# A change to a kernel

A Trainium2 kernel in Tile. Each change is traced through the code before it is run; then its result is given, and at the end why.

## The inputs

From the reference program:

~~~python
D_MODEL = 1024
BATCH = 1
SEQ = 256
DEPTH = 2
CTX_LEN = 256
GRID_W = 64
N_MIXERS = 2
D_FF = 4 * D_MODEL
S5_GROUP_CH = 16
S5_GROUPS = D_MODEL // S5_GROUP_CH
S5_STATE = 64
S5_DT_MIN = 1e-3
S5_DT_MAX = 1e-1
GDN_KEY_HEADS = 8
GDN_VALUE_HEADS = 16
GDN_HEAD_DIM = 128
GDN_QK_DIM = GDN_KEY_HEADS * GDN_HEAD_DIM
GDN_V_DIM = GDN_VALUE_HEADS * GDN_HEAD_DIM
GDN_CHUNK = 64
GDN_CONV = 5
GDN_IN_DIM = 2 * GDN_QK_DIM + 2 * GDN_V_DIM + 4 * GDN_VALUE_HEADS
N_S5_LAYERS = (DEPTH + 1) // 2
N_GDN_LAYERS = DEPTH // 2
NORM_EPS = 1e-6
kernel_name = 'hybrid_s5_gated_deltanet_dit'
~~~

The reference program's inputs, by name, type and shape:

~~~text
x: float32 [1, 256, 1024]
c: float32 [1, 1024]
ctx: float32 [1, 256, 1024]
c_ctx: float32 [1024]
ada_w: float32 [2, 1024, 6144]
ada_b: float32 [2, 6144]
norm1_w: float32 [2, 1024]
norm2_w: float32 [2, 1024]
mlp_w1: float32 [2, 1024, 4096]
mlp_w2: float32 [2, 4096, 1024]
s5_lam_re: float32 [1, 2, 64, 64]
s5_lam_im: float32 [1, 2, 64, 64]
s5_log_dt: float32 [1, 2, 64]
s5_b_re: float32 [1, 2, 64, 64, 16]
s5_b_im: float32 [1, 2, 64, 64, 16]
s5_c_re: float32 [1, 2, 64, 16, 64]
s5_c_im: float32 [1, 2, 64, 16, 64]
s5_d: float32 [1, 1024]
s5_w_glu: float32 [1, 1024, 2048]
gdn_w_in: float32 [1, 1024, 6208]
gdn_conv_w: float32 [1, 5, 4096]
gdn_a_log: float32 [1, 2, 16]
gdn_dt_bias: float32 [1, 2, 16]
gdn_onorm_w: float32 [1, 128]
gdn_w_out: float32 [1, 2048, 1024]
final_norm_w: float32 [1024]
~~~

## The kernel

This version passes the check below. Parts that the changes do not touch are left out, as marked.

~~~python
from contextlib import ExitStack
import numpy as np
import concourse.bass as bass
import concourse.tile as tile
from concourse import mybir
from concourse._compat import with_exitstack
F32 = mybir.dt.float32
F32R = mybir.dt.float32r
F16 = mybir.dt.float16
BF16 = mybir.dt.bfloat16
AF = mybir.ActivationFunctionType
OP = mybir.AluOpType
# ... lines 13 to 18 left out
        self.slots = {}
        self.slot = {}
# ... lines 21 to 150 left out
        self.gen, self.prio, self.after, self.eng = gen, prio, [a for a in after if a], eng
        self.end, self.ready, self.gate = None, 0.0, None
        self.held = False
def drive(clock, tasks, grain=0.25, until=None):
    live = [t for t in tasks if t.end is None]
    while live and not (until and all(t.end is not None for t in until)):
# ... lines 157 to 249 left out
    live = [[x[2] if len(x) > 2 else 0, x[1], x[0]] for x in gens]
    live = [[s * n, n, g] for s, n, g in live]
# ... lines 252 to 263 left out
class K:
    def __init__(self, ctx, tc, ins, outs):
        self.tc, self.nc, self.I, self.O = tc, Timed(tc), ins, outs
# ... lines 267 to 274 left out
        self.naux = 0
# ... lines 276 to 279 left out
    def bank(self, name, tag="bank", **kw):
        return self.ps.tile([128, 512], F32, name=name, tag=tag, **kw)
    def pin(self, ins):
        return self.tc.keep_in_program_order(ins)
# ... lines 284 to 316 left out
    def ada(self, l, b, pool):
        nc = self.nc
        acc = self.bank(f"ada{l}{b}", "ada", bufs=1)
# ... lines 320 to 342 left out
        tp = self.bank(f"adat{l}{b}", "aux", bufs=self.naux) if self.naux else self.bank(f"adat{l}{b}")
# ... lines 344 to 494 left out
    def s5_we(self, b):
# ... lines 496 to 498 left out
        eb = self.ebx[b] = self.bank("ebx", "hold", bufs=2)[:, 0:256].rearrange("p (k l d g) -> p k l d g", k=2, l=8, d=2)
# ... lines 500 to 516 left out
    def s5_in(self, b):
        nc = self.nc
        for d in range(2):
            Sin = []
            for q in range(2):
                yield from self.Sslots.take()
                tp = self.bank("sint")
# ... lines 524 to 533 left out
            xp = self.bank("xin")
# ... lines 535 to 571 left out
    def s5_k(self, p, late):
# ... lines 573 to 576 left out
        for e in range(2):
            b = 2 * p + e
            Vv, W0, C0 = self.Vt[b], self.W0[b], self.C0[b]
            sp = self.bank("strip")
# ... lines 581 to 603 left out
        for e in range(2):
            b = 2 * p + e
            yp = self.bank("yl")
# ... lines 607 to 642 left out
    def s5_u(self, pool):
# ... lines 644 to 653 left out
        mp = self.bank("mod5")
# ... lines 655 to 681 left out
    def s5_out(self, b, s):
# ... lines 683 to 689 left out
        yp = self.bank("yp", "hold", bufs=2)
# ... lines 691 to 743 left out
class K2(K):
    def wsplit(self, src, shape, eng):
        nc = self.nc
        raw = self.wraw.tile([128, 1024], F32, name="wraw", tag="wraw")
# ... lines 748 to 759 left out
    def gate_bcast(self, l, vec, streams, scale, gates, name, tag=None, pool=None):
        nc = self.nc
        b, h = divmod(vec, 2)
        row = (pool or gates).tile([128, 512], F32, name=name + "r", **(dict(tag="Hs" if pool is self.late else "hf", bufs=2) if pool else {}))
        nc.sync.dma_start(row, self.arow[l, b])
        out = {}
        for s in streams:
            sel = (C_SELX, C_SELC)[s]
            g = out[s] = gates.tile([128, 1024], F32, name=f"{name}{s}", **(dict(tag=name) if pool else {}))
            for jj in range(2):
                j = 2 * h + jj
                ps = self.bank("gb", tag or "aux", bufs=self.naux) if tag or self.naux else self.bank("gb")
# ... lines 772 to 785 left out
    def norm_tile(self, pool, xt, l, vec, sc, s, hh, hl, t):
# ... lines 787 to 794 left out
        for half in range(2):
            tp = self.bank("ntp", "aux", bufs=self.naux)
# ... lines 797 to 807 left out
            o = [h[:, t // 2, 4 * half:4 * half + 4, cs] for h in (hh, hl)]
# ... lines 809 to 813 left out
            raw = self.wraw.tile([128, 1024], F32, name="wraw", tag="wraw")
# ... lines 815 to 848 left out
    def glu(self, s, pool):
# ... lines 850 to 852 left out
        for cg in range(4):
            ps = [self.bank("glu") for _ in range(2)]
# ... lines 855 to 876 left out
    def mlp(self, pool, hh, hl, xr, gate, order, done):
# ... lines 878 to 881 left out
        def second(g, h1):
            h1h, h1l = h1
            ws = self.stream.get(4)
            for t in order:
                for dh in range(2):
                    ps = self.bank("w2")
# ... lines 888 to 899 left out
        for g in range(8):
# ... lines 901 to 904 left out
            def first(ft, s):
                if ft not in banks:
                    banks[ft] = self.bank("w1")
                fs = slice(ft * 128, ft * 128 + 128)
                o = banks[ft] if s is None else banks[ft][:, 256 * s:256 * s + 256]
                for dt in range(8):
                    wh, wl = ws[dt // 2]
                    self.mm3(o, wh[:, dt % 2, fs], wl[:, dt % 2, fs], self.cols(hh, dt, s), self.cols(hl, dt, s), dt == 0, dt == 7)
# ... lines 913 to 942 left out
def s5_phase(ctx, k):
    nc = k.nc
    with ExitStack() as cs:
# ... lines 946 to 956 left out
        def ecs(b):
            p = k.bank("ecx")[:, 0:256]
# ... lines 959 to 969 left out
        VD = ()
        NV = 7
        we, ws, ins, V, Kk, outs = [], [], [], {}, {}, []
        k.early = E = k.pool(ce, "early", 1)
        k.ada_init(mid)
        lam = E.tile([128, 3, 64], F32, name="lam")
        nc.sync.dma_start(lam, k.I["lam"])
        nc.sync.dma_start(k.consts, k.I["consts"])
        ld = k.ada_load(0, 0, room)
        next(ld)
        k.sel = E.tile([128, 2, 320], F32, name="sel")
        nc.sync.dma_start(k.sel, k.I["sel"].rearrange("p a b c -> p a (b c)"))
        k.s5_wload(0)
        k.s5_vload(0, mid)
        nc.sync.dma_start(k.vecs, k.I["vecs"])
        s5d = mid.tile([128, 16], F32, name="s5d")
        nc.sync.dma_start(s5d, k.I["s5d"])
        for _ in range(3):
            next(ld)
        xg = k.s5_xn()
        for _ in range(8):
            next(xg)
        nc.gpsimd.memset(k.nsg[0:64], 1.0)
        nc.gpsimd.memset(k.nsg[64:128], -1.0)
        nc.gpsimd.tensor_tensor(k.dm, k.consts[:, C_MD:C_MD + 16].unsqueeze(1).to_broadcast([128, 16, 16]),
                                s5d.unsqueeze(2).to_broadcast([128, 16, 16]), op=OP.mult)
        k.s5_powers(lam)
        more = [(0, 1), (0, 2)]
        lds = T(seq(ld, *(k.ada_load(l, b) for l, b in more)), 0, [], "sync")
        a0 = T(k.ada(0, 0, mid), 0, [], "tensor")
        a1 = T(seq(*(k.ada(l, b, mid) for l, b in more)), 9, [a0], "tensor")
        xn = T(xg, 1, [], "vector")
        u = T(k.s5_u(mid), 2, [a0, xn], "vector")
        for b in range(8):
            we.append(T(k.s5_we(b), 2, we[-1:], "tensor"))
            ws.append(T(k.s5_w(b), 3, ws[-1:] + we[-1:], "vector"))
            ins.append(T(k.s5_in(b), 4, [ws[b], u] + ins[-2:-1], "tensor"))
        Ec = []
        for b in range(8):
            Ec.append(T(ecs(b), 1, Ec[-1:] + [V.get(b - 3)], "tensor"))
            if b >= NV:
                break
            V[b] = T(vgen(b), 5, [V.get(b - 1 - (b - 1 in VD)), Ec[b]], "gpsimd")
        k.Kslots = Slots(0)
        for p in range(NV // 2):
            Kk[p] = T(k.s5_k(p, mid), 7, [V[2 * p + 1], u, ws[2 * p + 1]], "tensor")
        rest = drive(k.clock, [lds, a0, a1, xn, u] + we + ws + ins + Ec + list(V.values()) + list(Kk.values()), until=ins + Ec)
        ce.close()
        k.late = k.pool(cs, "late", 1, reuse_waits="tile")
        k.yT = k.late.tile([128, 8, 512], F32, name="yT")
        k.ktp = k.pool(ck, "kt", 1, side="right", reuse_waits="tile")
        k.Kslots.free = NKT
        scan = [T(k.s5_scan(0, 31), 0, [], "vector"), T(k.s5_scan(31, 63), 0, [], "vector")]
        scan[0].after += ins
        scan[1].after = [scan[0]]
        for b in range(NV, 8):
            V[b] = T(vgen(b), 5, [V.get(b - 1 if b not in VD and b - 1 not in VD else b - 2), Ec[b]] if b not in VD else [Ec[b]], "vector" if b in VD else "gpsimd")
        for p in range(NV // 2, 4):
            Kk[p] = T(k.s5_k(p, mid), 2, [V[2 * p + 1]], "tensor")
        for b in range(8):
            outs.append(T(k.s5_out(b, 0), 1, [Kk[b // 2], scan[0]] + outs[-1:], "tensor"))
        rest = drive(k.clock, rest + scan + [V[b] for b in range(NV, 8)] + [Kk[p] for p in range(NV // 2, 4)] + outs,
                     until=outs + [a1, lds])
        ck.close()
        res = k.pool(ctx, "res", 1, side="right", reuse_waits="tile")
        xr = [res.tile([128, 1024], F32, name=f"xr{t}") for t in range(4)]
        for t in range(4):
            nc.sync.dma_start(xr[t], k.I["ctx" if t < 2 else "x"][t % 2 * 128:t % 2 * 128 + 128])
        cg = ctx.enter_context(ExitStack())
        k.glu_init(k.pool(cg, "glu", 1, side="right", reuse_waits="tile"), xr)
        blocks = [(k.I["w_glu"][cg, t], (2, 512)) for s in range(2) for cg in range(4) for t in range(4)]
        ld, sp = T(k.w_load(blocks), 0, [], "sync"), T(k.w_split(blocks), 0, [], "scalar")
        ys = [[], []]
        for b in range(8):
            ys[0].append(T(k.y_split(0, b), 0, [], "scalar"))
        for b in range(8):
            outs.append(T(k.s5_out(b, 1), 1, [Kk[b // 2], scan[1]] + outs[-1:], "tensor"))
            ys[1].append(T(k.y_split(1, b), 0, [outs[-1]], "scalar"))
        glu = T(k.glu(0, k.late), 4, [], "tensor")
        rest = drive(k.clock, rest + outs + ys[0] + ys[1] + [glu, ld, sp], until=ys[1] + [glu])
# ... lines 1050 to 1056 stand in the diff
    p = np.arange(128) % 64
    J, I = p[:, None], np.arange(64)[None, :]
    for d in range(2):
        c[:, M_INC + 64 * d:M_INC + 64 * d + 64] = np.where((I >= J, I <= J)[d], 0.0, NEG)
        a, b = (J, I) if d == 0 else (I, J)
        c[:, M_U + 64 * d:M_U + 64 * d + 64] = (I == J) | ((a % 2 == 0) & (b == a + 1))
        i, j = (J, I) if d == 0 else (I, J)
        for n, s in enumerate((2, 4, 8, 16, 32)):
            m = (i // (2 * s) == j // (2 * s)) & (i % (2 * s) >= s) & (j % (2 * s) < s)
            o = M_A + 64 * (5 * d + n)
            c[:, o:o + 64] = m | (I == J)
    c[:, M_ID:M_ID + 64] = I == J
    c[:, M_OFF:M_OFF + 64] = -1.0 * (I != J)
    r = np.arange(128)
    c[:, M_G] = np.where(r % 32 >= 16, 0.0, np.where(r < 64, -1.0, 1.0))
    c[:, M_G + 1] = (r % 32 < 16) & (r >= 64)
    return c
def host_layout2(i):
    out = host_weights(i)
    out["consts2"] = np.ascontiguousarray(host_consts2(), dtype=np.float32)
    return out
class K3(K2):
    def gdn_init(self, pool):
        nc, V, G = self.nc, self.nc.vector, self.nc.gpsimd
        P = self.g = pool
        c2 = self.c2 = P.tile([128, NCONST2], F32, name="c2")
        nc.sync.dma_start(c2, self.I["consts2"])
        self.cw = P.tile([128, 32, 5], F32, name="cw")
        nc.sync.dma_start(self.cw, self.I["conv"])
        self.onh = P.tile([128, 1], F32, name="on")
        nc.sync.dma_start(self.onh, self.I["onorm"])
        self.pp, self.npp = [], 0
        for n in range(2):
            t = P.tile([128, 524], F32, name=f"pp{n}")
            self.pin(G.memset(t, 0.0))
            self.pp.append(t)
        self.id16 = P.tile([128, 64], F16, name="id16")
        self.pin(G.tensor_copy(self.id16, c2[:, M_ID:M_ID + 64]))
        self.idm2 = P.tile([128, 128], F16, name="idm2")
        self.pin(G.tensor_scalar(self.idm2, self.ident, -2.0, None, op0=OP.mult))
        self.id1k = P.tile([128, 64], F32, name="id1k")
        self.pin(G.tensor_scalar(self.id1k, c2[:, M_ID:M_ID + 64], 1024.0, None, op0=OP.mult))
        V.tensor_scalar(self.cw, self.cw, 0.5, None, op0=OP.mult)
        V.tensor_scalar(self.onh, self.onh, 0.5, None, op0=OP.mult)
        self.nb, self.lo = [], []
        for n in range(2):
            for L, name in ((self.nb, "nb"), (self.lo, "lo")):
                L.append(P.tile([128, 8, 128], F16, name=f"{name}{n}"))
        self.cb = [self.bank(f"c{n}", f"c{n}", bufs=1) for n in range(NCH)]
        self.nhi, self.loeng = NHI, (G, V)
        self.wslot, self.hslot, self.wq = Slots(4), Slots(NHI), []
        self.pslot, self.cslot, self.fslot = Slots(NPR), Slots(2), Slots(2)
        self.oslot = [Slots(1) for _ in range(NCH)]
        self.v2 = []
        for x in range(NCH):
            self.v2.append([P.tile([128, 2, 128], F32, name=f"v2{x}{n}") for n in range(2)])
    def swapped(self, x, h, d, n):
        v = x[h, 1, d]
        ms = x.ap[1][0]
        return bass.AP(tensor=v.tensor, offset=v.offset, ap=[list(v.ap[0]), [2 * ms, 2], [-ms, 2], [1, n]])
    def gdn_gates(self, tmp, o):
        nc, V, G = self.nc, self.nc.vector, self.nc.gpsimd
        P, c2 = self.g, self.c2
        gc = tmp.tile([128, 2], F32, name="gc")
        nc.sync.dma_start(gc, self.I["gcol"])
        ps = o.pop("ps")
        room = iter(("ub0", "ub1", "ub0", "ub1", "ub0", "ub1", "N", "N"))
        def t():
            tag = next(room)
            return self.gw.tile([128, 512], F32, name="gt", tag=tag, bufs=2 if tag == "N" else NRB)
        gs, gm = c2[:, M_G:M_G + 1], c2[:, M_G + 1:M_G + 2]
        s, a, e = t(), t(), t()
        V.tensor_scalar(s, ps, gs, gc[:, 0:1], op0=OP.mult, op1=OP.add)
        self.pslot.give()
        V.scalar_tensor_tensor(a, s, -1.0, s, op0=OP.mult, op1=OP.max)
        nc.scalar.activation(e, a, AF.Exp, scale=-1.0)
        yield
        z, z2 = t(), t()
        q, r = a, t()
        V.tensor_scalar(z, e, 2.0, None, op0=OP.add)
        V.reciprocal(z, z)
        V.tensor_tensor(z, z, e, op=OP.mult)
        V.tensor_tensor(z2, z, z, op=OP.mult)
        yield
        V.tensor_scalar(r, z2, 2.0 / 15, None, op0=OP.mult)
        for k in (13, 11, 9, 7, 5, 3):
            V.scalar_tensor_tensor(r, r, 2.0 / k, z2, op0=OP.add, op1=OP.mult)
        yield
# ... lines 1145 to 1151 stand in the diff
        V.tensor_tensor(co, gs, ea, op=OP.subtract)
        lg = e
        V.tensor_scalar(lg, q, co, None, op0=OP.mult)
        GR = z2
        V.tensor_copy(GR[0:64], lg[0:64])
        m = z
        for d in range(2):
            r = slice(64 + 32 * d, 96 + 32 * d)
            G.memset(m[r], 1.0)
            G.memset(m[r, (0 if d == 0 else 63):512:64], 0.0)
            f = lambda x: x[r] if d == 0 else bass.AP(tensor=x.tensor, offset=x[r].offset + 511, ap=[list(x[r].ap[0]), [-1, 512]])
            V.tensor_tensor_scan(f(GR), f(m), f(lg), 0.0, op0=OP.mult, op1=OP.add)
        self.grd = self.dram.tile([2, 16, 512], F32, name="grd")
        for d in range(2):
            for h2 in range(2):
                r = 64 + 32 * d + h2
                dst = bass.AP(tensor=self.grd.tensor, offset=self.grd.offset + 8192 * d + 64 * h2, ap=[[1024, 8], [128, 8], [1, 64]])
                nc.sync.dma_start(dst, GR[r:r + 16:2].rearrange("p (c i) -> p c i", i=64))
        yield
        tp = self.tr("gtp")
        for b in range(4):
            nc.tensor.transpose(tp[:, b * 128:b * 128 + 128], GR[:, b * 128:b * 128 + 128], self.ident)
        lp = self.tr("glp")
        for k in range(8):
            for d in range(2):
                c = k if d == 0 else (3 - k if k < 4 else 11 - k)
                last = c * 64 + (63 if d == 0 else 0)
                o = k * 32 + d * 16
                nc.tensor.matmul(lp[:, o:o + 16], GR[64:128, last:last + 1].to_broadcast([64, 128]),
                                 self.ident[64:128, 64 + 32 * d:64 + 32 * d + 16], start=(k == 0 and d == 0), stop=(k == 7 and d == 1),
                                 skip_group_check=True)
        gt = t().rearrange("p (a b c d) -> p a b c d", a=4, b=2, c=2)
        V.tensor_copy(gt.rearrange("p a b c d -> p (a b c d)"), tp)
        gl = t()[:, 0:256].rearrange("p (a b c) -> p a b c", a=8, b=2)
        V.tensor_copy(gl.rearrange("p a b c -> p (a b c)"), lp[:, 0:256])
        self.gp = P.tile([128, 4, 2, 16], F32, name="gpn")
        V.tensor_tensor(self.gp, gt[:, :, 1, :, 0:16], gt[:, :, 0, :, 0:16], op=OP.subtract)
        self.egl = P.tile([128, 8, 2, 16], F32, name="egl")
        nc.scalar.activation(self.egl, gl, AF.Exp)
        gn = tmp.tile([128, 4, 2, 16], F32, name="gn")
        V.tensor_copy(gn, gt[:, :, 1, :, 0:16])
        self.egs = P.tile([128, 4, 2, 16], F32, name="egs")
        self.vsc = P.tile([128, 4, 2, 16], F32, name="vsc")
        pr = lambda x: x.rearrange("p (a b) h -> p a b h", a=2)
        glv = gl.rearrange("p (k e) d h -> p k e d h", e=2)
        for par in range(2):
            h = slice(64 * par, 64 * par + 64)
            for eo in range(2):
                d = eo ^ par
                src = lambda x: self.swapped(x, h, 1, 16) if d else pr(x[h, :, 0])
                V.tensor_copy(pr(self.egs[h, :, eo]), src(gn))
                V.tensor_tensor(pr(self.vsc[h, :, eo]), pr(glv[h, :, eo, d]), src(self.gp), op=OP.subtract)
        nc.scalar.activation(self.egs, self.egs, AF.Exp)
        nc.scalar.activation(self.vsc, self.vsc, AF.Exp)
        self.egs = self.egs.rearrange("p a b h -> p (a b) h")
        self.neg = P.tile([128, 8, 16], F32, name="neg")
        G.tensor_scalar(self.neg, self.egs, -1.0, None, op0=OP.mult)
        self.vsc = self.vsc.rearrange("p a b h -> p (a b) h")
        yield
    def gdn_proj(self, streams, out):
        while not self.wq:
            yield HOLD
        wh, wl = self.wq.pop(0)
        yield from self.pslot.take()
        ps = self.bank("proj", "pr", bufs=NPR)
        for n, s in enumerate(streams):
            o = ps if s is None else ps[:, 256 * s:256 * s + 256] if len(streams) > 1 else ps[:, 0:256]
            for dt in range(8):
                self.mm3(o, wh[:, dt], wl[:, dt], self.cols(self.hh, dt, s), self.cols(self.hl, dt, s), dt == 0, dt == 7)
                if dt == 7 and n == len(streams) - 1:
                    self.hslot.give()
                if dt % 2:
                    yield
        out["ps"] = ps
    def conv_silu(self, st, ct, lat_only, out):
        nc, V = self.nc, self.nc.vector
        yield from self.cslot.take()
        ps = st.pop("ps")
        pp = self.pp[self.npp % 2]
        self.npp += 1
# ... lines 1232 to 1257 left out
    def tr(self, name):
        return self.bank(name, "t", bufs=NT)
    def post_qk(self, p, q, st, ps):
# ... lines 1261 to 1269 left out
        tp = self.tr("kp")
        for b in range(nb):
            nc.tensor.transpose(tp[:, b * 128:b * 128 + 128], fc[:, b * 128:b * 128 + 128], self.ident)
        kn = st[name + "n"] = W.tile([128, nb, 128], F32, name=name + "n", bufs=1 if q else NQK)
# ... lines 1274 to 1290 left out
        tp = self.tr("kTp")
        for b in range(nb):
            nc.tensor.transpose(self.placed(tp[:, b // 2 * 256:b // 2 * 256 + 256], b % 2), kn[:, b], self.ident)
        kt = st[name + "t"] = W.tile([128, 2 * nb, 64], F32, name=name + "t", bufs=NQK)
        nc.scalar.copy(kt.rearrange("p a b -> p (a b)"), tp[:, 0:nb * 128])
        yield
    def prep_kk(self, p, st):
# ... lines 1298 to 1300 left out
        kk = self.tr("kk")
# ... lines 1302 to 1314 left out
    def post_v(self, p, h2, st, ps):
# ... lines 1316 to 1320 left out
        vs = st["vs", h2] = W.tile([128, 4, 128], F32, name=f"vs{h2}", bufs=NRB)
        t = self.tr("vt")
# ... lines 1323 to 1336 left out
    def gdn_t(self, p, d, st):
        nc, V, G = self.nc, self.nc.vector, self.nc.gpsimd
        W, c2 = self.gw, self.c2
        tb = lambda name: self.bank(name, f"t{d}", bufs=1)
# ... lines 1341 to 1352 left out
        nc.scalar.activation(X, X, AF.Exp)
# ... lines 1354 to 1358 left out
        ibd = st["ibd", d] = W.tile([128, 2, 2, 64], F32, name=f"ibd{d}", bufs=NRB)
# ... lines 1360 to 1410 left out
        u = W.tile([128, 512], F32, name=f"ub{d}", bufs=NRB)
# ... lines 1412 to 1414 left out
    def gdn_chain(self, p, h2, st):
# ... lines 1416 to 1418 left out
        x = (2 * p + h2) % NCH
# ... lines 1420 to 1426 left out
        for n in range(8):
            cs = (n, 3 - n if n < 4 else 11 - n)
            rows = [slice(64 * (c % 2), 64 * (c % 2) + 64) for c in cs]
            ms, lat = MS[n], n >= 4
            if S is None:
                r0 = vs[:, ms]
            else:
                for d in range(2):
                    mm(ks[rows[d]], kt[:, cs[d]], S[:, d])
                r0 = new("r0", [128, 128])
                V.scalar_tensor_tensor(r0, ks, col(self.neg, n), vs[:, ms], op0=OP.mult, op1=OP.add)
                if lat:
                    for d in range(2):
                        mm(qs[rows[d]], qt[:, cs[d] - 4], S[:, d])
                yield
            for d in range(2):
                mm(vp[rows[d]], st["ub", d][rows[d], cs[d] // 2, h2], r0[rows[d]])
            if n < 7:
                v2 = self.v2[x][n % 2]
                for d in range(2):
                    nc.scalar.activation(v2[rows[d], d], vp[rows[d]], AF.Identity, scale=self.vsc[rows[d], n, hd:hd + 1])
            if n == 4:
                yield from self.oslot[x].take()
                oacc = st["o", h2] = new("oa", [128, 2, 128])
            if lat:
                oa = oacc[:, ms - 2]
                if n < 6:
                    nc.scalar.activation(oa, qs, AF.Identity, scale=col(self.egs, n))
                else:
                    V.scalar_tensor_tensor(oa, qs, col(self.egs, n), oa, op0=OP.mult, op1=OP.add)
                vn = new("vn", [128, 128])
                nc.scalar.copy(vn, vp)
            yield
            if n < 7:
                mm(kv, kn[:, ms], v2.rearrange("p d e -> p (d e)"))
                Sn = new("S", [128, 2, 128], 2)
                if S is None:
                    nc.scalar.copy(Sn.rearrange("p d e -> p (d e)"), kv)
                else:
                    for d in range(2):
                        V.scalar_tensor_tensor(Sn[:, d], S[:, d], self.egl[:, n, d, hd:hd + 1], kv[:, 128 * d:128 * d + 128],
                                               op0=OP.mult, op1=OP.add)
                S = Sn
                yield
            if lat:
                for d in range(2):
                    mm(op[rows[d]], st["ibd", d][rows[d], cs[d] // 2 - 2, h2], vn[rows[d]])
                V.tensor_tensor(oa, oa, op, op=OP.add)
                yield
    def gdn_read(self, p, st):
        nc, V = self.nc, self.nc.vector
        W = self.gw
        oss = W.tile([128, 2, 2], F32, name="oss")
        on = W.tile([128, 2, 2, 128], F32, name="onb", bufs=1)
        for h2 in range(2):
            for m in range(2):
                nc.scalar.activation(on[:, h2, m], st["o", h2][:, m], AF.Square, accum_out=oss[:, h2, m:m + 1])
        yield
        orr = self.rpow(oss.rearrange("p a b -> p (a b)"), 4, 1.0 / 128)
        yield
        for h2 in range(2):
            for m in range(2):
                nc.scalar.activation(on[:, h2, m], st["o", h2][:, m], AF.Identity, scale=orr[:, 2 * h2 + m:2 * h2 + m + 1])
            self.oslot[(2 * p + h2) % NCH].give()
        yield
        t = self.tr("ot")
        for m in range(2):
            for h2 in range(2):
                nc.tensor.transpose(self.placed(t[:, 256 * h2:256 * h2 + 256], m), on[:, h2, m], self.ident)
        for h2 in range(2):
            yo = W.tile([128, 256], F32, name="yo", bufs=1)
            V.scalar_tensor_tensor(yo, t[:, 256 * h2:256 * h2 + 256], self.onh, st["zs", h2], op0=OP.mult, op1=OP.mult)
            nc.sync.dma_start(self.od[2 * p + h2], yo)
        yield
    def placed(self, v, m):
        return bass.AP(tensor=v.tensor, offset=v.offset + 128 * m, ap=[list(v.ap[0]), [64 * (2 * (m ^ 1) + 1 - 2 * m), 2], [1, 64]])
    def gdn_out(self, h, rd):
        nc = self.nc
        yield from self.fslot.take()
        while not self.wq:
            yield HOLD
        wh, wl = self.wq.pop(0)
        if h == 0:
            self.wo = [self.tr("wo"), self.bank("wo", "t0", bufs=1), self.bank("wo", "t1", bufs=1), self.bank("wo", "pr", bufs=NPR)]
        o = self.gw.tile([128, 256], F32, name="of", tag="fc")
        nc.sync.dma_start(o, self.od[h])
        yield
        oh, ol = [self.gw.tile([128, 256], F32R, name=n, tag=t) for n, t in (("oh", "cacc"), ("ol", "cth"))]
        nc.scalar.copy(oh, o)
        nc.gpsimd.tensor_tensor(ol, o, oh.bitcast(F32), op=OP.subtract)
        yield
        for t in range(2):
            sl = slice(t * 128, t * 128 + 128)
            for dh in range(2):
                self.mm3(self.wo[2 * t + dh], oh[:, sl], ol[:, sl], wh[:, dh], wl[:, dh], h == 0, h == 15)
            if t:
                self.fslot.give()
                self.hslot.give()
            yield
    def gdn_result(self, pool, xl, gate):
        nc = self.nc
        for t in range(2):
            for dh in range(2):
                cs = slice(dh * 512, dh * 512 + 512)
                m = pool.tile([128, 512], F32, name="wom", bufs=2)
                nc.vector.tensor_tensor(m, self.wo[2 * t + dh], gate[:, cs], op=OP.mult)
                (nc.gpsimd if dh else nc.vector).tensor_tensor(xl[t][:, cs], xl[t][:, cs], m, op=OP.add)
    def gdn_zero(self):
        for t in self.nb + self.lo + [t for v in self.v2 for t in v]:
            self.pin(self.nc.gpsimd.memset(t, 0.0))
            yield
    def gdn_phase(self, tmp):
        full, lat = (None,), (1,)
        I, T = self.I, Task
        st, blocks, pj, tasks, o = [dict() for _ in range(8)], [], [], [], {}
        ago = lambda L, n: L[-n] if len(L) >= n else []
        tt, ch, rd, zz, fl, qq = [], [], [], [], [], []
        def proj(src, cols, prio, out):
            blocks.append((src, (8, 128)))
            pj.append(T(self.gdn_proj(cols, out), prio, pj[-1:], "tensor"))
            tasks.append(pj[-1])
            return pj[-1]
        def queries(p):
            x = {}
            j = proj(I["w_in"][p], lat, 4, x)
            qq.append(T(self.post_qk(p, 1, st[p], x), 3, [j] + ago(ch, NQK), "scalar"))
            tasks.append(qq[-1])
        def gates(p):
            zz.append([])
            for h2 in range(2):
                x = {}
                j = proj(I["w_in"][8 + 2 * p + h2], lat, 4, x)
                zz[p].append(T(self.post_z(p, h2, st[p], x), 3, [j] + ago(rd, 2), "scalar"))
            tasks.extend(zz[p])
        def read(p):
# ... lines 1562 to 1569 stand in the diff
            self.loeng = (self.nc.gpsimd,) * 2
            yield
        tasks.append(T(alone(), 0, [j], "gpsimd"))
        zero = T(self.gdn_zero(), 3, [j], "gpsimd")
        tasks += [g, zero]
        for p in range(8):
# ... lines 1576 to 1582 stand in the diff
            for h2 in range(2):
                x = {}
                j = proj(I["w_in"][32 + 2 * p + h2], full, 4, x)
                v.append(T(self.post_v(p, h2, st[p], x), 3, [j] + ago(ch, NRB), "scalar"))
            tt.append([T(self.gdn_t(p, d, st[p]), 1, [g, zero, kk] + ago(tt, 1)[d:d + 1] + ago(ch, NRB), "gpsimd") for d in range(2)])
            for h2 in range(2):
                fl.append(T(self.gdn_chain(p, h2, st[p]), 0, tt[p] + [v[h2]] + ([fl[-NCH]] if len(fl) >= NCH else []), "tensor"))
            ch.append(fl[-2:])
            tasks += [k, kk] + v + tt[p] + ch[p]
            if p >= LZ:
                if p > LZ:
                    gates(p - LZ)
                read(p - LZ)
        for p in range(8 - LZ, 8):
            gates(p)
            read(p)
        if "w_out" in I:
            blocks += [(I["w_out"][h], (2, 512)) for h in range(16)]
            wo = [pj[-1]]
            for h in range(16):
                wo.append(T(self.gdn_out(h, rd[h // 2]), 5, wo[-1:] + rd[h // 2] + tt[7], "tensor"))
            tasks += wo[1:]
        tasks += [T(self.w_load(blocks), 0, [], "sync"), T(self.w_split(blocks), 3, [], "scalar")]
        self.clock.base = max(self.clock.base, self.clock.tc.cur_priority + 1)
        drive(self.clock, tasks)
_CHIP = ["x", "ctx", "cc", "ada_w", "ada_b", "vecs", "lam", "bc", "s5d", "sel", "consts", "w_glu", "w1", "w2", "w_in", "w_gate",
         "gcol", "conv", "onorm", "w_out", "fnorm", "consts2"]
@with_exitstack
def tile_backbone(ctx, tc, *args):
    ins = dict(zip(_CHIP, args[:-1]))
    k = K3(ctx, tc, ins, args[-1])
    nc = k.nc
    I = ins
    xd = k.dram.tile([2, 128, 1024], F32, name="xd")
    k.wraw = k.pool(ctx, "wraw", 4, side="right")
    c0 = ctx.enter_context(ExitStack())
    xr, cg, rest = s5_phase(c0, k)
    k.stream = Stream(k, nc.vector)
    cp = ctx.enter_context(ExitStack())
    k.ps = cp.enter_context(k.tc.tile_pool(name="ps0", bufs=5, space=bass.MemoryType.PSUM, reuse_waits="tile"))
    k.naux = 2
    new = lambda c, name, bufs=1: k.pool(c, name, bufs, reuse_waits="tile")
    hp = new(ctx, "hp")
    hh, hl = hp.tile([128, 2, 8, 256], F32R, name="hh"), hp.tile([128, 2, 8, 256], F32R, name="hl")
    with ExitStack() as c2:
        wr = new(c2, "wr", 7)
        np_ = new(c2, "nrm")
        for g in range(9):
            k.stream.todo += [(I["w1"][0, g, t], (2, 512)) for t in range(4) if g < 8]
            k.stream.todo += [(I["w2"][0, g - 1, t], (1, 1024)) for t in range(4) if g > 0]
        sc = k.mod_cols(0, 4, 2)
        def norm(t):
            k.norm_tile(np_, xr[t], 0, 3, sc, 1 - t // 2, hh, hl, t)
            yield
        glu = Task(k.glu(1, np_), 4, [], "tensor")
        drive(k.clock, rest + [glu] + [Task(norm(t), 1, [glu] if t > 1 else [], "vector") for t in range(4)])
        cg.close()
        k.wr, k.nlo = wr, 7
        p = new(c2, "mlp")
        g2 = k.gate_bcast(0, 5, (1, 0), 1.0, p, "g2")
        k.filler = (x for b in range(3) for x in k.ada_steps(1, b, np_))
        sc1 = []
        def after(t):
            if not sc1:
                sc1.append(k.mod_cols(1, 1, 1))
            if t >= 2:
                nc.sync.dma_start(xd[t - 2], xr[t])
            k.norm_tile(np_, xr[t], 1, 0, sc1[0], 1 - t // 2, hh, hl, t)
        k.mlp(p, hh, hl, xr, [g2[1], g2[1], g2[0], g2[0]], (2, 3, 0, 1), after)
    c0.close()
    cp.close()
# ... lines 1654 to 1660 stand in the diff
        k.gdn_init(new(c2, "gp"))
        k.gw = new(c2, "gw", 2)
        k.gdn_phase(new(c2, "gt"))
    with ExitStack() as c2:
        k.wr, k.nlo = new(c2, "wr2", 8), 8
        p = new(c2, "res1")
        xl = [p.tile([128, 1024], F32, name=f"xl{t}") for t in range(2)]
        for t in range(2):
            nc.sync.dma_start(xl[t], xd[t])
        with ExitStack() as c4:
# ... lines 1671 to 1676 stand in the diff
        for t in range(2):
            k.norm_tile(np_, xl[t], 1, 3, sc, 0, hh, hl, t)
        pp = new(c2, "mlp1")
        for g in range(9):
            k.stream.todo += [(I["w1"][1, g, t], (2, 512)) for t in range(4) if g < 8]
            k.stream.todo += [(I["w2"][1, g - 1, t], (1, 1024)) for t in range(4) if g > 0]
        g4 = k.gate_bcast(1, 5, (0,), 1.0, pp, "g4")
        k.mlp(pp, hh, hl, xl, [g4[0], g4[0]], (0, 1), lambda t: None)
        k.final(p, xl)
_OUTS = [((1, 256, 1024), 'float32')]
def kernel(**inputs):
    import concourse.bacc as _bacc
    from concourse.bass_utils import run_bass_kernel_spmd as _run
    nc = _bacc.Bacc("TRN2", target_bir_lowering=False, num_devices=1)
    lay = host_layout(inputs)
    lay.update(host_layout2(inputs))
    arrays, args = {}, []
    for name in _CHIP:
        a = lay[name]
        arrays[f"in_{name}_dram"] = a
        args.append(nc.dram_tensor(f"in_{name}_dram", a.shape, mybir.dt.from_np(a.dtype), kind="ExternalInput").ap())
    args.append(nc.dram_tensor("out_0_dram", _OUTS[0][0], F32, kind="ExternalOutput").ap().rearrange("b s d -> (b s) d"))
    with tile.TileContext(nc, schedule_with_timeline_sim=True) as tc:
        tile_backbone(tc, *args)
    r = _run(nc, [arrays], core_ids=[0])
    return np.asarray(r.results[0]["out_0_dram"]).reshape(_OUTS[0][0])
~~~

## The check

Each version is built for the chip and then run in the instruction-level simulator with its race detector on. The run must end, and the outputs must be finite and agree with the reference within bounds. A version can fail by a data race, a semaphore race, a deadlock, NaN or inf, wrong values, a read of memory that it has not written, or a refusal by the build. The simulator fills memory that was never written with NaN and refuses most reads of bytes that still belong to an earlier tile. Tile gives a tile its slot at its first write; tiles of one tag take their slots in the order in which the code first writes them, while other ready work may be reordered; a deadlock over slots is found when the kernel is built. The race detector takes semaphore waits and drains, with what follows from them, as order. Queue order serves between TensorE's matmuls and transposes, except in the row-tile case below; on another engine it does not order a compute instruction's write after an earlier compute instruction's read, whatever the distance. It also counts as data races, when nothing orders them, two engines on one PSUM bank and 32-partition quadrant, reads included; two matmuls from different row tiles of one tiling mode into one bank and quadrant; and two Pool instructions in which different Q7 cores both read or both write the same 16 partitions, the cores being counted from each operand's start partition. A wait on an engine's compute instruction covers its earlier compute instructions. Most reads of SBUF or PSUM bytes last written under another tensor's name are refused, padding included.

## Change 1, to the kernel above

~~~diff
--- before.py
+++ after.py
@@ -1050,7 +1050,7 @@
     return xr, cg, rest
 NEG = -1e30
 M_INC, M_U, M_A, M_ID, M_OFF, M_G, NCONST2 = 0, 128, 256, 896, 960, 1024, 1026
-NPR, NT, NQK, NCH, NHI, NRB, LZ = 1, 2, 4, 3, 2, 3, 2
+NPR, NT, NQK, NCH, NHI, NRB, LZ = 2, 1, 4, 3, 2, 3, 2
 MS = (0, 1, 1, 0, 2, 3, 3, 2)
 def host_consts2():
     c = np.zeros((128, NCONST2), np.float32)
@@ -1145,7 +1145,7 @@
         V.scalar_tensor_tensor(q, r, 2.0, z, op0=OP.add, op1=OP.mult)
         V.scalar_tensor_tensor(q, s, 0.0, q, op0=OP.max, op1=OP.add)
         ea = tmp.tile([128, 1], F32, name="ea")
-        nc.scalar.activation(ea, gc[:, 1:2], AF.Exp)
+        self.pin(nc.scalar.activation(ea, gc[:, 1:2], AF.Exp))
         co = tmp.tile([128, 1], F32, name="co")
         V.tensor_scalar(ea, ea, 1.0, None, op0=OP.add)
         V.tensor_tensor(ea, ea, gm, op=OP.mult)
@@ -1562,8 +1562,6 @@
             rd.append([T(self.gdn_read(p, st[p]), 2, ch[p] + zz[p], "gpsimd")])
             tasks.extend(rd[p])
         queries(0)
-        gates(0)
-        queries(1)
         j = proj(I["w_gate"], (1, 0), 0, o)
         g = T(self.gdn_gates(tmp, o), 0, [j], "vector")
         def alone():
@@ -1576,7 +1574,9 @@
             x = {}
             j = proj(I["w_in"][24 + p], full, 4, x)
             k = T(self.post_qk(p, 0, st[p], x), 3, [j] + ago(ch, NQK), "scalar")
-            if p > 1:
+            if p == 0:
+                gates(0)
+            else:
                 queries(p)
             kk = T(self.prep_kk(p, st[p]), 3, [k, qq[p]] + ago(tt, 2), "tensor")
             v = []
@@ -1654,7 +1654,7 @@
     cp = ctx.enter_context(ExitStack())
     k.ps = cp.enter_context(k.tc.tile_pool(name="ps1", bufs=1, space=bass.MemoryType.PSUM, reuse_waits="tile"))
     k.filler = iter(())
-    k.hh, k.hl = hh, hl
+    k.hh, k.hl, k.naux = hh, hl, NT
     k.od = k.dram.tile([16, 128, 256], F32, name="od")
     with ExitStack() as c2:
         k.wr = new(c2, "wr")
@@ -1671,6 +1671,7 @@
             pp = new(c4, "wout")
             k.gdn_result(pp, xl, k.gate_bcast(1, 2, (0,), 1.0, pp, "g3", "t")[0])
         cp.close()
+        k.naux = 2
         k.ps = c2.enter_context(k.tc.tile_pool(name="ps2", bufs=6, space=bass.MemoryType.PSUM, reuse_waits="tile"))
         np_ = new(c2, "nrm1")
         sc = k.mod_cols(1, 4, 3)
~~~

### Trace

1. The diff, hunk by hunk.
 - Constants: `NPR` 1 to 2, `NT` 2 to 1. This touches PSUM tags "pr" and "t" and `pslot = Slots(NPR)`.
 - `gdn_gates`: the Exp that writes `ea` is now wrapped in `self.pin`. Tile `ea` [128,1].
 - `gdn_phase`: `gates(0)` and `queries(1)` leave their place before the `w_gate` projection.
 - Pair loop: `gates(0)` runs at p = 0 after the key projection, and `queries(p)` at p ≥ 1.
 - ps1 set-up: `k.naux` becomes `NT` = 1. It is the `bufs` of the "gb" bank.
 - After `cp.close()`: `k.naux = 2` is restored for ps2.

2. PSUM space in ps1. Tags c0, c1, c2 have `bufs=1` each (`NCH` = 3), so 3 banks. Tags t0 and t1 take 2. "pr" takes 2 and "t" takes 1. The total is 3 + 2 + 2 + 1 = 8. Before, it was 3 + 2 + 1 + 2 = 8. The Trainium skill's PSUM page gives 8 banks of 2 KiB per partition, so the pool fits exactly and no space refusal follows.

3. "pr" with two banks. `gdn_proj` takes `pslot` and then allocates `bank("proj", "pr", bufs=NPR)`. Slots are 2 and banks are 2, and projections are chained by `pj[-1:]`. Projection 1 takes bank 0 and projection 2 takes bank 1. Projection 3 waits in `take()` until a reader such as `self.pslot.give()` in `gdn_gates` has been traced. Could two projections share a bank × quadrant? Each has a bank of its own, and the third first writes only after a release. This closes.

4. The pinned Exp. It reads `gc[:, 1:2]` (loaded by `nc.sync.dma_start(gc, ...)`) and writes `ea`. By its operands it depends on the DMA only. The Exp before it in the code, on `a`, depends on the gate projection, which is already traced. Operands and engine are unchanged and legal. No printed line makes an earlier pinned ScalarE instruction depend on `ea`.

5. Reordered projections. `proj` appends to `blocks` and `pj` together, so `wq` keeps matching the weights. The new order is: query 0, `w_gate`, key 0, z 0 and z 0', v 0 and v 0', key 1, query 1, and so on.
 - p = 0: `kk` names `qq[0]`, which exists from `queries(0)`.
 - p = 1: `queries(1)` runs before `kk` names `qq[1]`.
 - p = 2: `read(0)` names `zz[0]`, appended at p = 0; `p > LZ` is false, so there is no second `gates(0)`.
 - p = 3: `gates(1)` appends `zz[1]`, then `read(1)`.
 - The tail calls `gates(6)`, `read(6)`, `gates(7)`, `read(7)`, so indices 6 and 7 agree.
 - `alone` and `zero` name `j`, still the `w_gate` projection, since the `j` inside `gates` is local.
 No index is missed.

6. "t" with one bank, in `gdn_gates`. `tp = self.tr("gtp")` is written by four transposes, and `lp = self.tr("glp")` is written before `V.tensor_copy(gt..., tp)` stands in the code. Does `lp` block its own release? `tp` is released by that copy. The copy needs only `tp` and a `t()` tile of tag "N", never `lp`. Scheduling happens on leaving the context, so the copy can be placed while the `lp` matmuls wait. Slower, but no cycle.

7. Other short users: "kp" then "kTp" in `post_qk`, "kk", "vt", "ot". The printed part of `post_qk` makes "kTp" depend on `kn`, whose producing lines are partly left out. "kTp" is read by `nc.scalar.copy(kt..., tp[:, 0:nb * 128])`. Nothing printed makes the release of "kp" depend on "kTp".

8. The long user. `gdn_out` at h = 0 does `self.wo = [self.tr("wo"), self.bank("wo", "t0", bufs=1), self.bank("wo", "t1", bufs=1), self.bank("wo", "pr", bufs=NPR)]`. `wo[0]` is in tag "t", whose only bank it now occupies. It is accumulated by `mm3(self.wo[2 * t + dh], ..., h == 0, h == 15)` over h = 0..15. Its last reader is in `gdn_result`. So from the first `w_out` matmul until that read, tag "t" has no free bank. Before, a second bank remained.

9. Who else asks for "t" in that span? `gdn_read` does `t = self.tr("ot")`. Task `gdn_out(0)` names `pj[-1]`, `rd[0]` and `tt[7]`, not `rd[1]` to `rd[7]`. `rd[7]` needs `ch[7]`, which itself starts after `tt[7]`. If `gdn_out(0)` is traced before `rd[7]`, then "ot" of pair 7 waits for `wo[0]`, while `wo[0]` waits for head 14, which reads `od` written by `rd[7]`. Whether the tracing order does this depends on `drive`, whose body is left out. This cycle is possible, not proved.

10. The call after the phase: `k.gdn_result(pp, xl, k.gate_bcast(1, 2, (0,), 1.0, pp, "g3", "t")[0])`. The argument is evaluated first, so `gate_bcast` is traced before any read of `wo`. Its bank is `self.bank("gb", tag or "aux", bufs=self.naux)` with tag "t" and `naux` = 1: the same tag and the same single slot, and `cp.close()` comes only later.
 - First trip, jj = 0: "gb" needs the "t" slot. `wo[0]` was first written earlier in the code, so it holds the slot.
 - `wo[0]` frees it after `nc.vector.tensor_tensor(m, self.wo[2 * t + dh], gate[:, cs], op=OP.mult)` at t = 0, dh = 0.
 - That multiply reads `gate[:, 0:512]`, half of the `g3` tile.
 The lines between the "gb" allocation and the end of `gate_bcast` are left out. The function returns `out[s] = g`, and `ps` is the only printed bank from which the broadcast of `row` through `sel` can fill `g`.

11. Can something break that circle? With the old numbers, "gb" jj = 0 and then jj = 1 passed through the second "t" bank, so the gate was finished while `wo[0]` stayed held. With one bank, "gb" waits for the release of `wo[0]`, that release waits for the multiply, the multiply waits for the gate, and the gate waits for "gb". Reordering cannot put "gb" ahead, because tiles of one tag are first written in code order, and the `wo` matmuls stand earlier in `gdn_phase`. Setting `k.naux` to `NT` only makes the declared `bufs` agree; it adds no bank. The second "pr" bank is another tag and cannot serve. The circle stands on every schedule.

12. Last hunk. `k.naux = 2` comes after `cp.close()` and before `mod_cols` and `norm_tile` in ps2: "aux" takes 2 banks out of the pool, as with the value that held before. Nothing arises there.

13. Weighing. The reordering, the pin and the PSUM total hold. The certain fault is the slot cycle on tag "t" between `wo[0]` and "gb" in the `w_out` stage. The possible one, on the same slot, is between `wo[0]` and "ot". Both are slot waits that close on themselves, found when the kernel is built, before any value is computed. The forecast is a deadlock.

Verdict before the run: it deadlocks (chance of passing: 4 in 100).

### Result

The version deadlocked.

~~~text
DeadlockException: Deadlock detected!
Tile ot_15854 (needed by I-15855, InstMatmult from kernel.py::125) is waiting for a slot of tag 't' of pool 'ps1' (bufs=1); all of that tag's slots are held by wo_15471.
Tile wraw_16287 (needed by I-16288, InstDMACopy from kernel.py::125) is waiting for a slot of tag 'wraw' (without tag= or offset=, a tile's tag is its name) of pool 'wraw' (bufs=4); all of that tag's slots are held by wraw_16230, wraw_16236, wraw_16242, wraw_16248.
If the tiles on a line above must be live at the same time, raise bufs= for their tag or give some of them another tag.
  line 1700, in kernel: with tile.TileContext(nc, schedule_with_timeline_sim=True) as tc:
~~~

## Trying a fix

Step 9: `ot_15854` waits for the one slot of tag 't' in 'ps1', which `wo_15471` holds; `wraw_16287` likely only queues behind. `NT` = 1 set it off. A repair must free "t" for "ot" and for steps 10 and 11's "gb"; "pr" now has two banks.

~~~diff
--- before.py
+++ after.py
@@ -1508,5 +1508,5 @@
         wh, wl = self.wq.pop(0)
         if h == 0:
-            self.wo = [self.tr("wo"), self.bank("wo", "t0", bufs=1), self.bank("wo", "t1", bufs=1), self.bank("wo", "pr", bufs=NPR)]
+            self.wo = [self.bank("wo", "pr", bufs=NPR), self.bank("wo", "t0", bufs=1), self.bank("wo", "t1", bufs=1), self.bank("wo", "pr", bufs=NPR)]
         o = self.gw.tile([128, 256], F32, name="of", tag="fc")
         nc.sync.dma_start(o, self.od[h])
~~~

`wo[0]` and `wo[3]` take the two "pr" banks after the last projection, so "ot" and "gb" pass through "t". The total stays 3 + 2 + 2 + 1 = 8. New risk: `wo` now waits for the readers of both last z projections. The original waited for the last one alike, and priority 3 goes before 5, so a pass is likely. Chance of passing: 85 in 100.

The patched version passed the check.

The pass confirms that moving `wo[0]` off tag "t" cures the fault for the check, though the patched version was not run on a chip. No cycle arose through "pr"; that priority 3 goes before 5 guessed at the left-out `drive`. "A repair must free" overstates: `NT` = 2 with `NPR` = 1 gave a second slot. Given up: head 0 can wait for two projection banks' readers. No run tested "gb" alone.

## Why change 1 failed

The rule comes from the message: a tile waits while all slots of its tag are held. It decides the case because "ot" lies on the path to `wo[0]`'s own release: `gdn_read` writes `self.od[2 * p + h2]`, later heads load it, and the accumulation ends only at `h == 15`. The same `self.tr("wo")` call stood in the first kernel, protected by the second slot of `NT` = 2.

On a chip. The build stops while the instructions are being ordered, so no program exists and nothing reaches a chip.

The trace in hindsight. The forecast was right, but the cause ranked first is not the reported one. Step 9 drew the reported cycle with "ot" and left it as "possible, not proved", because the body of `drive` is left out; the result settles that doubt. Step 13 put "gb" first as "The certain fault", while the message names an "ot" tile, which stands before `gate_bcast` in code order. The "gb" cycle of steps 10 and 11 was never reported and rests partly on left-out lines of `gate_bcast`; the patched version lacks it, since `wo[0]` no longer holds "t". The 8 banks in step 2 recount correctly.

To carry over. When a change cuts the slots of a PSUM tag, find the tile of that tag with the longest life and check that each tile of the tag that is first written during that life and on which its release depends still has a slot; a tile off that path may simply wait.
